# A change to a kernel

A Trainium2 kernel in Tile. Each change is traced through the code before it is run; then its result is given, and at the end why.

## The inputs

From the reference program:

~~~python
D_MODEL = 1024
BATCH = 1
SEQ = 1024
DEPTH = 1
CHUNK = 64
SUB = 16
N_SUB = CHUNK // SUB
EPS = 1e-6
A_HEADS = 8
A_DK = 128
A_KEY = A_HEADS * A_DK
A_DV = D_MODEL // A_HEADS
B_HEADS = 4
B_KEY = D_MODEL // 2
B_DK = B_KEY // B_HEADS
B_DV = D_MODEL // B_HEADS
B_RANK = 16
B_GATE_NORM = 16.0
C_HEADS = 8
C_DK = 128
C_KEY = C_HEADS * C_DK
C_DV = D_MODEL // C_HEADS
C_CONV = 4
C_QKV = 2 * C_KEY + D_MODEL
D_FF = 4 * D_MODEL
N_BRANCH = 3
SPLITS = (A_KEY, A_KEY, D_MODEL, D_MODEL,
          B_KEY, B_KEY, D_MODEL, B_RANK, D_MODEL,
          C_QKV, C_HEADS, C_HEADS, D_MODEL,
          N_BRANCH * D_MODEL)
N_IN = 2 * A_KEY + 2 * D_MODEL + 2 * B_KEY + 2 * D_MODEL + B_RANK + C_QKV + 2 * C_HEADS + D_MODEL + N_BRANCH * D_MODEL
_first_inputs = first_inputs
_narrow_inputs = first_inputs
D_MIX = D_MODEL
HEAD_DIM = 64
A_WIDTH = 3 * D_MIX // 8
A_HEADS_2 = A_WIDTH // HEAD_DIM
A_BLOCK = 128
B_WIDTH = 3 * D_MIX // 8
B_HEADS_2 = B_WIDTH // HEAD_DIM
def setup_inputs(seed=0):
    out = dict(first_inputs(seed))
    for name, value in second_inputs(seed + 1).items():
        if name != "x":
            out[name + "_2"] = value
    return out
def setup_inputs(seed=0):
    import zlib
    import numpy as np
    out = dict(_drawn_inputs(seed))
    spreads = {}
    factors = {'norm_mix_g_2': 8.0,
     'a_v_norm_g_2': 8.0,
     'a_spatial_w_2': 2.679,
     'a_spatial_b_2': 8.0,
     'b_conv_b_2': 8.0,
     'b_rg_w_2': 8.0,
     'b_rg_b_2': 64.0,
     'b_ig_w_2': 7.202,
     'b_ig_b_2': 64.0,
     'b_lambda_2': 4.785,
     'c_a_re_2': 64.0,
     'c_a_im_2': 39.048,
     'c_log_dt_2': 6.667,
     'c_b_re_2': 58.112,
     'c_b_im_2': 59.992,
     'c_c_re_2': 57.696,
     'c_c_im_2': 60.248,
     'c_glu_w_2': 7.092,
     'c_glu_b_2': 8.0,
     'mix_out_norm_g_2': 8.0,
     'norm_ffn_g_2': 8.0,
     'router_group_w_2': 4.708,
     'router_group_b_2': 8.0,
     'router_expert_w_2': 5.799,
     'router_expert_b_2': 64.0,
     'expert_w_gate_2': 4.708,
     'expert_w_up_2': 4.353,
     'expert_w_down_2': 4.366,
     'final_norm_g_2': 8.364}
    for name, (base, spread) in spreads.items():
        noise = np.random.default_rng([zlib.crc32(name.encode()), seed]).standard_normal(out[name].shape)
        drawn = base * np.exp(spread * noise) if base else spread * noise
        out[name] = jnp.asarray(drawn.astype(out[name].dtype))
    for name, factor in factors.items():
        out[name] = (out[name] * factor).astype(out[name].dtype)
    return out
~~~

## The kernel

This version passes the check below. Parts that the changes do not touch are left out, as marked.

~~~python
import math
from contextlib import ExitStack
import concourse.bass as bass
import concourse.tile as tile
from concourse import mybir
from concourse._compat import with_exitstack
import concourse._compat as _compat
def _quiet(msg, *args, **kwargs):
    pass
_compat.warn_once_per_call_stack = _quiet
_compat.log.warn_once_per_call_stack = _quiet
F32 = mybir.dt.float32
# ... lines 13 to 16 left out
OP = mybir.AluOpType
AX = mybir.AxisListType
PSUM = bass.MemoryType.PSUM
DRAM = bass.MemoryType.DRAM
POOL = mybir.EngineType.Pool
PE = mybir.EngineType.PE
T = 1024
D = 1024
NT = 8
EPS = 1e-6
PASSES = ((0, 0), (0, 1), (1, 0))
def bcast_rows(ap, n, parts=128):
    return bass.AP(tensor=ap.tensor, offset=ap.offset, ap=[[0, parts], [1, n]])
class Kern:
# ... lines 31 to 37 stand in the diff
        s.clk = 0.0
        s.cst = ctx.enter_context(tc.tile_pool(name="cst", bufs=1))
        s.dr = ctx.enter_context(tc.tile_pool(name="dr", bufs=1, space=DRAM))
        s.pp = ctx.enter_context(tc.tile_pool(name="pp", bufs=1, space=PSUM))
        s.consts()
    def emit(s, name, ap, view=None):
        if name in s.dbg:
            d = s.dbg[name]
            s.nc.sync.dma_start(view(d) if view else d, ap)
    def pool(s, name, side=None):
        return s.tc.tile_pool(name=name, bufs=1, side=side, reuse_waits="tile")
    def mm(s, out, a, b, start=True, stop=True, **kw):
        n, m = math.prod(b.shape[1:]), math.prod(a.shape[1:])
        s.clk += (max(n, 2 * m) if b.dtype == F32R else 4 * max(n, m)) / 2400.0
        return s.nc.tensor.matmul(out, a, b, start=start, stop=stop, **kw)
# ... lines 53 to 56 left out
        return s.pp.tile([128, 512], F32, name="pd", tag="pd", bufs=4)
    def psl(s):
        return s.pp.tile([128, 512], F32, name="pl", tag="pl", bufs=2)
    def pss(s):
        return s.pp.tile([128, 512], F32, name="ps", tag="ps", bufs=1)
    def pst(s):
        return s.pp.tile([128, 512], F32, name="pt", tag="pt", bufs=1)
    def consts(s):
        nc, cst = s.nc, s.cst
        with s.pool("cw") as w:
# ... lines 67 to 78 left out
            s.ident = cst.tile([128, 128], F32, name="ident")
            nc.vector.tensor_scalar(s.ident, dff, 0.0, None, op0=OP.is_equal)
            s.ge = cst.tile([128, 128], F32, name="ge")
            nc.vector.tensor_scalar(s.ge, dff, 0.0, None, op0=OP.is_ge)
            s.mneg = cst.tile([128, 128], F32, name="mneg")
            nc.vector.tensor_scalar(s.mneg, s.ge, 1.0, 1e30, op0=OP.subtract, op1=OP.mult)
            s.ones = cst.tile([128, 128], F32, name="ones")
            nc.vector.memset(s.ones, 1.0)
            s.gt = gt = cst.tile([128, 128], F32, name="gt")
            nc.vector.tensor_scalar(gt, dff, 0.0, None, op0=OP.is_gt)
            s.lev = {}
            for h in (1, 2, 4, 8, 16):
                a = w.tile([128, 128], F32, name="lva", bufs=2)
                nc.vector.scalar_tensor_tensor(a, xf, float(h), gt, op0=OP.is_ge, op1=OP.mult)
# ... lines 93 to 100 stand in the diff
        nc.gpsimd.tensor_tensor(out, out, s.mhalf[:, :n], op=OP.pow)
    def split(s, dst, src, n):
        s.nc.scalar.copy(dst[:, 0], src)
        s.nc.vector.tensor_sub(dst[:, 1], src, dst[:, 0].bitcast(F32))
    def piece(s, parts, k, at=None):
        raw = s.wp.tile([128, 512], F32, name="wr", tag="wr", bufs=2)
        off = 0
        for ap in parts:
            n = ap.shape[2]
            s.nc.sync.dma_start(raw.rearrange("p (k n) -> p k n", k=k)[:, :, off:off + n], ap)
# ... lines 111 to 115 left out
            w = wp.tile([128, 2, 512], F32R, name="wh", tag=tag, bufs=bufs)
        else:
            w = at
        rv = raw.rearrange("p (k n) -> p k n", k=k)[:, :, :off]
# ... lines 120 to 131 left out
    def g_dense_ch(s, hT, W, evac, ths=(0, 1), ns=(0, 1)):
        acc = {}
        for kp in range(4):
            for n in ns:
                for th in ths:
# ... lines 137 to 139 left out
                    for k in range(2):
                        for i, (a, b) in enumerate(PASSES):
                            s.mm(ps, W[kp][:, a, k, n * 128:(n + 1) * 128], hT[th][:, b, 2 * kp + k, :],
# ... lines 143 to 149 left out
    def g_dense_tok(s, hT, W, evac, tps=range(4)):
        acc = {}
        for kp in range(4):
            for tp in tps:
# ... lines 154 to 156 left out
                for j in range(2):
                    t = 2 * tp + j
                    for k in range(2):
                        for i, (a, b) in enumerate(PASSES):
                            s.mm(ps[:, j * 256:(j + 1) * 256],
# ... lines 162 to 176 left out
    def drive(s, blocks, queues):
        cur, state = None, [None] * len(queues)
        while True:
            best, moved = None, False
            for n, q in enumerate(queues):
                if state[n] is None:
                    if not q:
                        continue
                    state[n] = [q.pop(0), s.clk, None]
                st = state[n]
                if st[2] is not None:
                    if not st[2]():
                        continue
                    st[1:] = [max(st[1], s.clk), None]
                if st[1] > s.clk:
                    best = st[1] if best is None else min(best, st[1])
                    continue
                w = next(st[0], False)
                if w is False:
                    state[n] = None
                else:
                    st[1:] = [s.clk, w] if callable(w) else [s.clk + w, None]
                moved = True
                break
            if moved:
                continue
            if cur is None:
                for i, (ok, fn) in enumerate(blocks[:s.AHEAD]):
                    if ok is None or ok():
                        cur = fn()
                        blocks.pop(i)
                        break
            if cur is not None:
                if next(cur, False) is False:
                    cur = None
            elif best is not None:
                s.idle = getattr(s, "idle", 0) + best - s.clk
                s.clk = best
            else:
                assert not blocks and not any(state), "stuck"
                return
    def to_T(s, src, dst, t4):
        nc = s.nc
        for g in range(2):
            pt = s.psl()
# ... lines 222 to 229 left out
    def phase0(s, hT):
        nc, A = s.nc, s.A
# ... lines 232 to 234 left out
        def norm(t):
            xt = s.wc.tile([128, D], F32, name="xt", tag="wc", bufs=3)
            nc.sync.dma_start(xt, x[t])
            h = s.wc.tile([128, D], F32, name="h0", tag="ic", bufs=4)
# ... lines 239 to 252 left out
    def phase1(s):
        nc, tc, A = s.nc, s.tc, s.A
        O = s.OFF
        w_in = A["w_in"][0]
        yT_d = s.dr.tile([D, T], F32, name="yT_d")
        with ExitStack() as es:
            hp = es.enter_context(s.pool("hT1"))
            hT = [hp.tile([128, 2, 8, 512], F32R, name=f"hT{i}") for i in range(2)]
            s.wc = es.enter_context(s.pool("wc"))
            wk = es.enter_context(s.pool("wk"))
            s.wk = wk
            s.nb_d = s.dr.tile([32, 1024], F32, name="nb_d")
            s.yb_d = s.dr.tile([32, 1024], F32, name="yb_d")
            s.Y = s.wc.tile([128, 8, 128], F32, name="Y")
            nc.gpsimd.memset(s.Y, 0.0)
            s.x = s.phase0(hT)
            for t in range(4):
                next(s.x)
            s.params1()
            with tc.manual_schedule(engines={PE}):
                s.units(hT, w_in, yT_d)
        return yT_d
    def units(s, hT, w_in, yT_d):
# ... lines 276 to 282 stand in the diff
            return lambda: free[tag] >= n
        def flush(j):
            if {("A", 2 * j), ("A", 2 * j + 1), ("B", j), ("C", 2 * j), ("C", 2 * j + 1)} <= flag:
                QF.append(s.flush_y(j, yT_d))
        def gate(key, tag, off_g, off_m, onorm):
            def fn():
                free[tag] -= 1
                G = yield from s.gates(hT, w_in, off_g, off_m, onorm, tag, 2 if tag == "G" else 1)
                flag.add(key)
                s.Gs[key] = G
# ... lines 293 to 296 left out
        blocks = []
        def first():
            free["ic"] -= 2
            free["ia"] -= 3
            P = P0
            W1 = s.wcols(w_in, (O["c_q"], 128), (O["c_k"], 128),
                         at=(V0[:, 0], V0[:, 1], (s.wk, "wa", 2), (s.wk, "wa", 2)))
            W2 = s.wcols(w_in, (O["a_q"], 128), (O["a_f"], 128), at=(None, None, None, (s.wk, "G", 2)))
            outs, ev1 = s.conv_block((0, 8))
            qkf, ev2 = s.branch_a(0)
            n = 0
            for W, ev in ((W1, ev1), (W2, ev2)):
                for _ in s.g_dense_ch(hT, W, ev, ths=(0,)):
                    n += 1
                    if n % 8 == 6:
# ... lines 312 to 317 stand in the diff
            yield from s.g_dense_ch(hT, W2, ev2, ths=(1,))
            QA.append(s.gla(qkf, ("A", 0), 0, 0, 128, 0, 0.5, True, flush))
        blocks.append((None, first))
        for j in range(4):
            for hh in range(2):
                h = 2 * j + hh
                P = dict(h=h, j=j, hh=hh) if h else P0
                def cqk(P=P, h=h):
                    free["ic"] -= 2
                    W = s.wcols(w_in, (O["c_q"] + h * 128, 128), (O["c_k"] + h * 128, 128))
# ... lines 328 to 330 left out
                    QC.append(s.chain_c(P, flush))
                def cv(P=P, h=h):
                    free["ic"] -= 1
                    W = s.wcols(w_in, (O["c_v"] + h * 128, 128))
# ... lines 335 to 337 left out
                    flag.add(("cv", h))
                def aqf(h=h, j=j, hh=hh):
                    free["ia"] -= 3
                    W = s.wcols(w_in, (O["a_q"] + h * 128, 128), (O["a_f"] + h * 128, 128))
                    qkf, ev = s.branch_a(h)
                    yield from s.g_dense_ch(hT, W, ev)
                    QA.append(s.gla(qkf, ("A", h), j, hh * 128, 128, hh * 128, 0.5, True, flush))
                def v(j=j, off=O["a_i"], key="VA"):
                    free["V"] -= 1
                    s.V = yield from s.v_block(hT, w_in, off + j * 256)
                    flag.add((key, j))
                if h:
                    blocks.append((ready("ic", 2), cqk))
                blocks.append((ready("ic", 1), cv))
                if hh == 0:
                    blocks.append((ready("V", 1), v))
                if h:
                    blocks.append((ready("ia", 3), aqf))
                blocks += [gate(("GA", h), "G", O["a_g"] + h * 128, O["m"] + h * 128, on["hgrn_onorm"]),
                           gate(("GC", h), "Gc", O["c_g"] + h * 128, O["m"] + 2048 + h * 128,
                                on["gdn_onorm"])]
            def bqk(j=j):
# ... lines 360 to 372 stand in the diff
        wk = s.wk
        lg = wk.tile([128, 8], F32, name="lg")
        nc.scalar.dma_start(lg, A["hgrn_lb_logits"][0].rearrange("(h p) -> p h", p=128))
        e = wk.tile([128, 8], F32, name="lbe")
        nc.vector.tensor_sub(e, lg, lg)
        nc.scalar.activation(e, e, AF.Exp)
        r = wk.tile([128, 8], F32, name="lbr")
# ... lines 380 to 384 left out
        s.lb_half = cst.tile([128, 8], F32, name="lb_half")
        nc.vector.tensor_scalar(s.lb_half, lb, -0.5, 0.5, op0=OP.mult, op1=OP.add)
        s.lb_nhalf = cst.tile([128, 8], F32, name="lb_nhalf")
        nc.vector.tensor_scalar(s.lb_nhalf, lb, 0.5, -0.5, op0=OP.mult, op1=OP.add)
        s.lb_off = cst.tile([128, 8], F32, name="lb_off")
        nc.vector.tensor_add(s.lb_off, s.lb_half, lb)
        s.on = {}
        for n, w in (("hgrn_onorm", 128), ("gla_onorm", 256), ("gdn_onorm", 128)):
            t = cst.tile([128, w], F32, name=n)
            nc.scalar.dma_start(t, bcast_rows(A[n], w))
            s.on[n] = t
        s.gkb = cst.tile([128, 4], F32, name="gkb")
        nc.scalar.dma_start(s.gkb, A["gla_b_gk"][0].rearrange("(h p) -> p h", p=128))
        s.cw = cst.tile([128, 4, 24], F32, name="cw")
        for i in range(4):
            nc.scalar.dma_start(s.cw[:, i], A["gdn_conv"][0][i].rearrange("(c p) -> p c", p=128))
    def small1(s, hT, w_in):
        nc, A, cst, wk = s.nc, s.A, s.cst, s.wk
        O = s.OFF
        raw = s.wc.tile([128, 8, 32], F32, name="wsr", tag="be", bufs=1)
        v = w_in.rearrange("(k p) n -> p k n", p=128)
        nc.scalar.dma_start(raw[:, :, 0:16], v[:, :, O["b_gk"]:O["b_gk"] + 16])
        nc.scalar.dma_start(raw[:, :, 16:32], v[:, :, O["c_a"]:O["c_a"] + 16])
        ws = s.wc.tile([128, 2, 256], F32R, name="wss", tag="br", bufs=1)
        s.split(ws, raw.rearrange("p k n -> p (k n)"), 256)
        sm = s.wc.tile([32, T], F32, name="sm", tag="E", bufs=1)
        for th in range(2):
            ps = s.psl()
            for k in range(8):
                for i, (a, b) in enumerate(PASSES):
                    s.mm(ps[:32], ws[:, a, k * 32:(k + 1) * 32], hT[th][:, b, k, :],
# ... lines 416 to 440 stand in the diff
                                s.ident[:32, :32])
        ab = wk.tile([128, 2, 8, 8], F32, name="cab")
        pv = pt[:, :256].rearrange("p (c n) -> p c n", c=8)
        for i in range(2):
            nc.vector.tensor_copy(ab[:, i].rearrange("p h c -> p c h"), pv[:, :, 16 + 8 * i:24 + 8 * i])
        dtb = wk.tile([128, 2, 8], F32, name="dtb")
        nc.scalar.dma_start(dtb[:, 0], bcast_rows(A["gdn_dt_bias"], 8))
        nc.scalar.dma_start(dtb[:, 1], bcast_rows(A["gdn_a_log"], 8))
        ea = wk.tile([128, 8], F32, name="ea")
        nc.scalar.activation(ea, dtb[:, 1], AF.Exp)
        xa = wk.tile([128, 8, 8], F32, name="xa")
        nc.vector.tensor_add(xa, ab[:, 0], dtb[:, 0, :, None].to_broadcast([128, 8, 8]))
        u = wk.tile([128, 8, 8], F32, name="xu")
        nc.scalar.activation(u, xa, AF.Abs)
        nc.scalar.activation(u, u, AF.Exp, scale=-1.0)
        nc.scalar.activation(u, u, AF.Ln, bias=1.0)
        nc.vector.scalar_tensor_tensor(u, xa, 0.0, u, op0=OP.max, op1=OP.add)
        la = xa.rearrange("p h c -> p (h c)")
        nc.vector.scalar_tensor_tensor(la.rearrange("p (h c) -> p h c", h=8), u, -1.0,
                                       ea[:, :, None].to_broadcast([128, 8, 8]),
                                       op0=OP.mult, op1=OP.mult)
        s.beta = cst.tile([128, 64], F32, name="beta")
        nc.scalar.activation(s.beta, ab[:, 1].rearrange("p h c -> p (h c)"), AF.Tanh, scale=0.5)
# ... lines 464 to 466 left out
        s.mm(pb[:, :64], s.ge, la)
        s.mm(pb[:, 64:128], s.ones, la)
        s.bcol = cst.tile([128, 64], F32, name="bcol")
        nc.vector.tensor_copy(s.bcol, pb[:, :64])
        s.alast = cst.tile([128, 64], F32, name="alast")
        nc.scalar.activation(s.alast, pb[:, 64:128], AF.Exp)
        s.kds = cst.tile([128, 64], F32, name="kds")
        nc.vector.tensor_sub(s.kds, pb[:, 64:128], s.bcol)
        nc.scalar.activation(s.kds, s.kds, AF.Exp)
        s.nbe = cst.tile([128, 64], F32, name="nbe")
        nc.scalar.activation(s.nbe, s.bcol, AF.Exp)
        nc.vector.scalar_tensor_tensor(s.nbe, s.nbe, -1.0, s.beta, op0=OP.mult, op1=OP.mult)
        s.hbeta = cst.tile([128, 64], F32, name="hbeta")
        nc.vector.tensor_scalar(s.hbeta, s.beta, 0.5, None, op0=OP.mult)
        s.rows = s.dr.tile([2, 64, 128], F32, name="rows")
        yield 2.0
        pr = s.pst()
        s.tr(pr[:64, 0:128], s.bcol, s.ident)
        s.tr(pr[:64, 128:256], s.beta, s.ident)
        rw = s.wc.tile([64, 256], F32, name="rw", tag="oc", bufs=1)
# ... lines 487 to 494 stand in the diff
        W = s.wcols(w_in, (off_g, 128), (off_m, 128))
        ob = onorm[:, None, :].to_broadcast([128, 2, 128])
        def ev(tp, ps):
            t = wk.tile([128, 2, 256], F32, name="tg", tag="te", bufs=s.B_TE)
            nc.scalar.activation(t, ps, AF.Tanh, scale=0.5)
            nc.gpsimd.tensor_scalar(t[:, :, 128:], t[:, :, 128:], 1.0, None, op0=OP.add)
            nc.gpsimd.tensor_mul(t[:, :, 128:], t[:, :, 128:], ob)
            nc.vector.scalar_tensor_tensor(t[:, :, :128], t[:, :, :128], 1.0, ps[:, :, :128],
                                           op0=OP.add, op1=OP.mult)
            nc.vector.tensor_mul(G[:, 2 * tp:2 * tp + 2], t[:, :, :128], t[:, :, 128:])
        yield from s.g_dense_tok(hT, W, ev)
        return G
    def finish(s, y, po, cs, dv, G, gc, rho, osc, first):
        nc, wk = s.nc, s.wk
        n = len(cs)
        sq = wk.tile([128, 512], F32, name="osq", tag="tmp2", bufs=2)
# ... lines 511 to 524 left out
        tmp = None if first else wk.tile([128, 512], F32, name="oy", tag="tmp2", bufs=2)
        for i, c in enumerate(cs):
            dst = y[:, c, gc:gc + dv] if first else tmp[:, i * dv:(i + 1) * dv]
            for e in range(dv // 128):
                x = slice(e * 128, (e + 1) * 128)
                nc.vector.scalar_tensor_tensor(dst[:, x], pv[:, i, x], r[:, i:i + 1], G[e][:, c],
# ... lines 531 to 534 left out
    def gla(s, qkf, key, j, vc, dv, gc, osc, first, flush):
        nc, wk, flag, free = s.nc, s.wk, s.flag, s.free
        q, k, f = qkf
        AT = wk.tile([128, 8, 128], F32, name="AT", tag="wa", bufs=2)
        idb = s.ident[:, None, :].to_broadcast([128, 4, 128])
        yield 2.5
        for g in range(2):
            ps = s.psl()
            for c in range(4):
                x = slice((4 * g + c) * 128, (4 * g + c + 1) * 128)
                s.mm(ps[:, c * 128:(c + 1) * 128], k[:, x], q[:, x])
# ... lines 546 to 550 left out
        while h <= 64:
            if h <= 16:
                ps = s.psl()
                m = 64 // h
                for c in range(8):
                    x = slice(c * 128, (c + 1) * 128)
                    s.mm(ps[:, c * 64:(c + 1) * 64], k[:, x],
                         q[:, x].rearrange("p (b two h) -> p b two h", two=2, h=h)[:, :, 1])
                mb = s.lev[h].rearrange("p (b two h) -> p b two h", two=2, h=h)[:, None, :, 1]
                nc.vector.copy_predicated(
                    AT.rearrange("p c (b two h) -> p c b two h", two=2, h=h)[:, :, :, 1],
                    mb.to_broadcast([128, 8, m, h]),
                    ps.rearrange("p (c b h) -> p c b h", c=8, h=h))
            elif h == 32:
                ps = s.psl()
                for b in (0, 64):
                    for c in range(8):
                        o = c * 128 + b
                        s.mm(ps[b:b + 32, c * 32:(c + 1) * 32], k[:, o:o + 32], q[:, o + 32:o + 64],
# ... lines 570 to 572 left out
            else:
                ps = s.psl()
                for c in range(8):
                    s.mm(ps[:64, c * 64:(c + 1) * 64], k[:, c * 128:c * 128 + 64],
                         q[:, c * 128 + 64:(c + 1) * 128], tile_position=(0, 0))
                nc.vector.tensor_copy(AT[:64, :, 64:], ps[:64].rearrange("p (c i) -> p c i", c=8))
            nb = T // (2 * h)
# ... lines 580 to 582 left out
            t1 = tv[:, :, 1:2].to_broadcast([128, nb, h])
            t0 = tv[:, :, 0:1].to_broadcast([128, nb, h])
            nc.gpsimd.tensor_mul(kv[:, :, 0], kv[:, :, 0], t1)
            nc.vector.tensor_mul(qv[:, :, 1], qv[:, :, 1], t0)
            nt = wk.tile([128, nb], F32, name="tot", tag="tmp2" if h == 1 else f"tot{2 * h}",
# ... lines 588 to 593 left out
        for g in range(2):
            pt = s.psl()
# ... lines 596 to 599 left out
        if key[0] == "A":
            need = {("VA", j), ("G" + key[0], key[1])}
        else:
            need = {("VB", j), ("GB", j, 0), ("GB", j, 1)}
        yield lambda: need <= flag and (j == 0 or ("Y", j - 1) in flag)
        yield 1.5
        G = [s.Gs[x] for x in sorted(need) if x[0] != "VA" and x[0] != "VB"]
# ... lines 607 to 611 left out
        for c in range(8):
# ... lines 613 to 616 left out
            if c < 7:
                pk = s.psl()
                s.mm(pk[:, :dv], KT[:, c], v)
# ... lines 620 to 625 left out
            s.mm(o, AT[:, c], v, stop=(S is None))
            if S is not None:
                s.mm(o, q[:, c * 128:(c + 1) * 128], S, start=False)
            S = S2[:, :dv]
            if c % n == n - 1:
                s.finish(s.yacc[j], po, list(range(c - n + 1, c + 1)), dv, G, gc, None, osc, first)
# ... lines 632 to 634 left out
        free["ia"] += 3
        free["G"] += len(G)
        if key[0] == "B" or key[1] % 2:
            free["V"] += 1
        flag.add(key)
        flush(j)
    def v_block(s, hT, w_in, off):
        nc, wk = s.nc, s.wk
        V = wk.tile([128, 8, 256], F32, name="V", tag="V", bufs=1)
        W = s.wcols(w_in, (off, 256))
        yield from s.g_dense_tok(hT, W, lambda tp, ps: nc.scalar.copy(V[:, 2 * tp:2 * tp + 2], ps))
        return V
    def branch_a(s, h):
        nc, wk = s.nc, s.wk
        q = wk.tile([128, T], F32, name="aq", tag="ia", bufs=3)
        k = wk.tile([128, T], F32, name="ak", tag="ia", bufs=3)
        f = wk.tile([128, T], F32, name="af", tag="ia", bufs=3)
        def ev(n, th, ps):
            x = slice(th * 512, (th + 1) * 512)
            t = wk.tile([128, 512], F32, name="ta", tag="te", bufs=s.B_TE)
            nc.scalar.activation(t, ps, AF.Tanh, scale=0.5)
            if n == 0:
                nc.vector.scalar_tensor_tensor(q[:, x], t, 1.0, ps, op0=OP.add, op1=OP.mult)
            else:
                nc.scalar.activation(f[:, x], t, AF.Identity, scale=s.lb_half[:, h:h + 1],
                                     bias=s.lb_off[:, h:h + 1])
# ... lines 661 to 663 left out
    def branch_b(s, hT, w_in, j):
        nc, wk, O = s.nc, s.wk, s.OFF
        W = s.wcols(w_in, (O["b_q"] + j * 128, 128), (O["b_k"] + j * 128, 128))
        q = wk.tile([128, T], F32, name="bq", tag="ia", bufs=3)
        k = wk.tile([128, T], F32, name="bk", tag="ia", bufs=3)
        f = wk.tile([128, T], F32, name="bf", tag="ia", bufs=3)
        nc.scalar.dma_start(f, s.fB[j])
# ... lines 671 to 674 left out
    def flush_y(s, j, yT_d):
        nc, wk = s.nc, s.wk
        y = s.yacc[j]
        yield s.W_FL
        for n in range(2):
            for g in range(2):
                pt = s.psl()
# ... lines 682 to 688 left out
        s.flag.add(("Y", j))
    def conv_silu(s, R, ci, role):
        nc, wk = s.nc, s.wk
        acc = s.wc.tile([128, T], F32, name=f"cv_{role}", tag="ic", bufs=4)
        nc.scalar.activation(acc, R, AF.Copy, scale=s.cw[:, 3, ci:ci + 1])
        for i in range(1, 4):
            nc.vector.scalar_tensor_tensor(acc[:, i:], R[:, :T - i], s.cw[:, 3 - i, ci:ci + 1],
                                           acc[:, i:], op0=OP.mult, op1=OP.add)
        for th in range(2):
            x = slice(th * 512, (th + 1) * 512)
            t = wk.tile([128, 512], F32, name="ct", tag="te", bufs=s.B_TE)
            nc.scalar.activation(t, acc[:, x], AF.Tanh, scale=0.5)
            nc.vector.scalar_tensor_tensor(acc[:, x], t, 1.0, acc[:, x], op0=OP.add, op1=OP.mult)
        return acc
    def conv_block(s, cis):
        nc, wk = s.nc, s.wk
        outs = []
        R = {}
        def ev(n, th, ps):
            if th == 0:
                R[n] = s.wc.tile([128, T], F32, name="raw", tag="raw", bufs=s.B_RAW)
            nc.scalar.copy(R[n][:, th * 512:(th + 1) * 512], ps)
            if th == 1:
                outs.append(s.conv_silu(R[n], cis[n], n))
        return outs, ev
    def tok_ss(s, src, keep, ss):
        nc, wk = s.nc, s.wk
        for g in range(2):
# ... lines 717 to 719 left out
            sq = wk.tile([128, 512], F32, name="csq", tag="tmp2", bufs=2)
# ... lines 721 to 726 left out
    def prep_c(s, P):
        nc, wk = s.nc, s.wk
        h, q, k = P["h"], P["q"], P["k"]
        hc = slice(h * 8, h * 8 + 8)
        def bc(t):
            return t[:, hc, None].to_broadcast([128, 8, 128])
        br = s.wc.tile([128, 8, 128], F32, name="br", tag="br", bufs=1)
        nc.scalar.dma_start(br.rearrange("p c i -> p (c i)"), bcast_rows(s.rows[0, h * 8], T))
        be = s.wc.tile([128, 8, 128], F32, name="be", tag="be", bufs=1)
        nc.scalar.dma_start(be.rearrange("p c i -> p (c i)"), bcast_rows(s.rows[1, h * 8], T))
        E = s.wc.tile([128, 8, 128], F32, name="E", tag="E", bufs=1)
        nc.vector.tensor_sub(E, br, bc(s.bcol))
        nc.gpsimd.tensor_add(E, E, s.mneg[:, None, :].to_broadcast([128, 8, 128]))
        nc.scalar.activation(E, E, AF.Exp)
        nc.scalar.activation(br, br, AF.Exp)
        nc.gpsimd.tensor_mul(be, be, E)
        yield s.W_PC
        Kt = s.wc.tile([128, 8, 128], F32, name="Kt", tag="wc", bufs=3)
        ss = wk.tile([128, 8], F32, name="css", bufs=3)
        yield from s.tok_ss(k, Kt, ss)
        s.free["ic"] += 1
        rk = wk.tile([128, 8], F32, name="rk", bufs=2)
        s.rsqrt(rk, ss, 1.0, 4 * EPS, 8)
        nc.vector.tensor_mul(Kt, Kt, rk[:, :, None].to_broadcast([128, 8, 128]))
# ... lines 751 to 755 left out
        kT = s.wc.tile([128, T], F32, name="kT", tag="wc", bufs=3)
# ... lines 757 to 763 left out
        for dst, rhs in ((be, kT), (E, q)):
            for g in range(2):
                ps = s.pst()
                for c in range(4):
                    x = slice((4 * g + c) * 128, (4 * g + c + 1) * 128)
                    s.mm(ps[:, c * 128:(c + 1) * 128], kT[:, x], rhs[:, x])
# ... lines 770 to 777 left out
        P.update(Kt=Kt, kT=kT, N=be, Q=E)
    def prep_v(s, P):
        nc, wk = s.nc, s.wk
        h, v = P["h"], P["v"]
        P["B"] = B = s.wc.tile([128, 8, 128], F32, name="Bv", tag="wc", bufs=3)
        for g in range(2):
# ... lines 784 to 786 left out
            sc = s.hbeta[:, h * 8 + 4 * g:h * 8 + 4 * g + 4, None].to_broadcast([128, 4, 128])
            nc.vector.tensor_mul(B[:, 4 * g:4 * g + 4], pt.rearrange("p (c d) -> p c d", c=4), sc)
            yield s.W_T
        s.free["ic"] += 1
    def base_inverse(s):
        nc, wk = s.nc, s.wk
        nb = s.wc.tile([128, 32, 32], F32, name="nb", tag="br", bufs=1)
        for g in range(4):
            nc.scalar.dma_start(nb[32 * g:32 * g + 32].rearrange("p j i -> p (j i)"), s.nb_d)
        X = s.wc.tile([128, 8, 32], F32, name="Xt", bufs=1)
        pr = s.wc.tile([128, 8, 32], F32, name="prd", bufs=1)
# ... lines 798 to 801 left out
        for i in range(1, 32):
            nc.vector.tensor_mul(pr[:, :, :i], X[:, :, :i],
                                 nb[:, None, :i, i].to_broadcast([128, 8, i]))
# ... lines 805 to 808 left out
    def inverse(s, P):
        nc, wk = s.nc, s.wk
# ... lines 811 to 814 left out
        X = s.wc.tile([128, 8, 128], F32, name="X", tag="br", bufs=1)
# ... lines 816 to 824 left out
        Tm = s.wc.tile([128, 8, 64], F32, name="Tm", tag="oc", bufs=1)
        for a in (0, 64):
# ... lines 827 to 829 left out
            for c in range(8):
                s.mm(ps[xb, c * 32:(c + 1) * 32], N[xa, c, xb], X[xa, c, xa],
# ... lines 832 to 836 left out
            for c in range(8):
                s.mm(ps[xa, c * 32:(c + 1) * 32], Tm[xb, c, :32], Y[xb, c, xb],
# ... lines 839 to 842 left out
            if a == 0:
                ps = s.pst()
                for c in range(8):
                    s.mm(ps[xb, c * 32:(c + 1) * 32], Y[xb, c, xb], Tm[xb, c, :32],
# ... lines 847 to 851 left out
        ps = s.pst()
        for c in range(8):
            s.mm(ps[up, c * 64:(c + 1) * 64], N[lo, c, up], X[lo, c, lo],
# ... lines 855 to 857 left out
        ps = s.pst()
        for c in range(8):
            s.mm(ps[lo, c * 64:(c + 1) * 64], Tm[up, c], Y[up, c, up],
                 tile_position=(64, 0))
        nc.scalar.mul(Y[lo, :, up], ps[lo].rearrange("p (c i) -> p c i", c=8), -1.0)
        yield s.W_T
    def chain_c(s, P, flush):
        nc, wk, h, j, hh, flag = s.nc, s.wk, P["h"], P["j"], P["hh"], s.flag
        yield from s.prep_c(P)
        yield lambda: ("cv", h) in flag
        yield from s.prep_v(P)
        with s.tc.high_priority(s.PRC):
            s.base_inverse()
        yield s.W_BI
        it = s.inverse(P)
        while True:
            with s.tc.high_priority(s.PRC):
                w = next(it, None)
            if w is None:
                break
            yield w
        need = {("GC", h), ("A", h)}
        yield lambda: need <= flag
        S = None
        for c in range(8):
            x = slice(c * 128, (c + 1) * 128)
            if c % 4 == 0:
                oc = s.wc.tile([128, 512], F32, name="oc", tag="oc", bufs=1)
            pb = s.pst()
            pk, pv, pS, po = (pb[:, i * 128:(i + 1) * 128] for i in range(4))
            def mm(o, a, b, start=False, stop=True):
                s.mm(o, a, b, start=start, stop=stop, skip_group_check=True)
            if S is None:
                r = P["B"][:, c]
            else:
                mm(pk, P["kT"][:, x], S, True)
# ... lines 894 to 897 left out
                yield s.W_R
            mm(pv, s.Y[:, c], r, S is None)
# ... lines 900 to 903 left out
            mm(po, P["Q"][:, c], vn, stop=S is None)
            if S is not None:
                mm(po, P["q"][:, x], S)
            if c < 7:
                mm(pS, P["Kt"][:, c], vn)
# ... lines 909 to 915 left out
            with s.tc.high_priority(s.PRC):
                nc.scalar.copy(oc[:, (c % 4) * 128:(c % 4 + 1) * 128], po)
            S = S2
            if c % 4 == 3:
                s.finish(s.yacc[j], oc, list(range(c - 3, c + 1)), 128, [s.Gs["GC", h]], hh * 128,
                         P["rho"][:, c - 3:c + 1], 128.0 ** -0.5, False)
            yield s.W_H
        s.free["ic"] += 1
        s.free["Gc"] += 1
        flag.add(("C", h))
# ... lines 926 to 930 left out
    def residual(s, pool, row, x_src, x_dst, gpost, gnext, hT, t, hr=2):
# ... lines 932 to 945 left out
    def phase2(s, hp, yT_d, x1_d):
        nc, tc, A = s.nc, s.tc, s.A
        w = A["w_out"][0].rearrange("(k p) n -> p k n", p=128)
        yv = yT_d.rearrange("(k p) t -> p k t", p=128)
        hT = [None, None]
        with s.pool("pw") as pw, s.pool("p2") as pl:
            yT = [hp.tile([128, 2, 8, 512], F32R, name="yT", tag="hT", bufs=2) for _ in range(2)]
            W = []
            for k in range(8):
                for kw in {0: (0, 1, 2, 3), 4: (4, 5, 6, 7)}.get(k, ()):
                    W.append([s.piece([w[:, kw:kw + 1, nh * 512:(nh + 1) * 512]], 1,
# ... lines 957 to 979 left out
    def phase3(s, hp, hT, x1_d, x2_d):
        nc, tc, A = s.nc, s.tc, s.A
# ... lines 982 to 984 left out
        with s.pool("p3") as pl:
            acc = pl.tile([128, 8, D], F32, name="acc")
            ups = {}
            def expand(fb):
                U = ups[fb] = {}
                def ev(n, th, ps):
                    if th == 0:
                        U[n] = pl.tile([128, 2, T], F32R, name="uT", tag="uT", bufs=s.LATE * 2)
# ... lines 993 to 998 left out
                s.dense_ch(hT, s.wcols(up, (fb * 256, 256)), ev)
            def contract(fbs, P, t, nh):
                ps = s.psd()
                n = 0
                for fb, p in zip(fbs, P):
                    for k in range(2):
                        for a, b in PASSES:
                            nc.tensor.matmul(ps, ups[fb][k][:, a, t * 128:(t + 1) * 128], p[k][:, b, 0, :],
# ... lines 1007 to 1014 left out
            def rows(fb, nh, at=None):
                return [s.piece([dv[:, 2 * fb + k:2 * fb + k + 1, nh * 512:(nh + 1) * 512]], 1, at)
                        for k in range(2)]
            for fb in range(16 - s.LATE):
                expand(fb)
                for nh in range(2):
                    P = rows(fb, nh)
                    for t in range(8):
                        contract([fb], [P], t, nh)
                if fb == 1:
# ... lines 1025 to 1027 left out
            for fb in late:
                expand(fb)
            with s.pool("p3b") as pb:
                gp = s.gain(pb, "ln_mlp_post")
                gn = s.gain(pb, "norm_mix_g_2")
                P = [[rows(fb, nh, (pb, "wd", 4 * s.LATE - 2) if nh == 0 or fb < 15 else None)
                      for fb in late] for nh in range(2)]
# ... lines 1035 to 1049 left out
    def s5_tables(s, pl):
        nc, A, cst = s.nc, s.A, s.cst
# ... lines 1052 to 1057 left out
        V.tensor_copy(src[:, 2], ldt[:, :, None].to_broadcast([8, 2, 64]))
        pt = s.pst()
# ... lines 1060 to 1064 left out
        are, aim, dt = k[:, 0], k[:, 1], k[:, 2]
        ex, th, sn, sh, em, c1, den, fr, fi, t, t2 = (k[:, i] for i in range(3, 14))
        nc.scalar.activation(dt, dt, AF.Exp)
        V.tensor_mul(ex, are, dt)
        V.tensor_mul(th, aim, dt)
        V.tensor_scalar(t, th, 0.15915494309189535, None, op0=OP.mult)
# ... lines 1071 to 1076 left out
        nc.scalar.activation(sh, th, AF.Sin, scale=0.5)
        nc.scalar.activation(em, ex, AF.Tanh, scale=0.5)
        nc.scalar.activation(t, ex, AF.Exp)
        V.scalar_tensor_tensor(em, t, 1.0, em, op0=OP.add, op1=OP.mult)
        s.r8 = cst.tile([128, 8], F32, name="r8")
        nc.scalar.activation(s.r8, ex, AF.Exp, scale=8.0)
        V.tensor_mul(c1, sh, sh)
        V.tensor_scalar(c1, c1, -2.0, None, op0=OP.mult)
        P = pl.tile([128, 2, 9, 8], F32, name="s5P")
# ... lines 1086 to 1106 left out
        for n in (1, 2, 4):
            lo, hi = slice(1, n + 1), slice(n + 1, 2 * n + 1)
            bc = [P[:, i, n:n + 1].to_broadcast([128, n, 8]) for i in range(2)]
# ... lines 1110 to 1116 left out
        s.cmul(B[:, 2], B[:, 3], B[:, 0], B[:, 1], fr[:, :, None].to_broadcast([128, 8, 16]),
               fi[:, :, None].to_broadcast([128, 8, 16]),
# ... lines 1119 to 1124 left out
        pt = s.pst()
# ... lines 1126 to 1132 left out
        for q in range(8):
            pw = [P[:, i, :, q:q + 1].to_broadcast([128, 9, 16]) for i in range(2)]
            cb = [C[:, i, q:q + 1].to_broadcast([128, 9, 16]) for i in range(2)]
            s.cmul(CP[:, 0, q], CP[:, 1, q], pw[0], pw[1], cb[0], cb[1],
                   tmp[:, :144].rearrange("p (a c) -> p a c", a=9))
            pw = [P[:, i, :8, q:q + 1].to_broadcast([128, 8, 16]) for i in range(2)]
            bb = [B[:, 2 + i, q:q + 1].to_broadcast([128, 8, 16]) for i in range(2)]
# ... lines 1140 to 1142 left out
        s.v_d = s.dr.tile([128, 2, 8, 144], F32, name="v_d")
        nc.scalar.dma_start(s.v_d, CP.rearrange("p a q t c -> p a q (t c)"))
        s.wt_d = s.dr.tile([128, 2, 8, 128], F32, name="wt_d")
# ... lines 1146 to 1154 left out
        s.k_d = s.dr.tile([16, 16, 128], F32, name="k_d")
        kt = pl.tile([16, 16, 128], F32, name="s5K")
        for g4 in range(4):
            ps = s.psl()
# ... lines 1159 to 1190 left out
        while n < 128:
            bc = [u[:, cur, i, :, None].to_broadcast([128, 8, n]) for i in range(2)]
# ... lines 1193 to 1196 left out
        s.z_d = s.dr.tile([128, 2, 8, 128], F32, name="z_d")
        nc.scalar.dma_start(s.z_d, Z)
    def phase4(s, hp, hT, x2_d, x3_d, hn_d, next_pools):
        nc, tc, A = s.nc, s.tc, s.A
# ... lines 1201 to 1203 left out
        def t4(name):
            return pl.tile([128, T], F32, name=name, tag="q4", bufs=17)
# ... lines 1206 to 1224 left out
        nc.scalar.activation(z[:, 0], lam, AF.Abs)
        nc.scalar.activation(z[:, 0], z[:, 0], AF.Exp, scale=-1.0)
# ... lines 1227 to 1238 left out
        gw = pl.tile([128, 2, 3, 128], F32, name="gwd")
        nc.gpsimd.memset(gw, 0.0)
        for i, n in enumerate(("b_rg_w_2", "b_ig_w_2")):
            for e in range(2):
                nc.scalar.dma_start(gw[e * 64:(e + 1) * 64, i, :, e * 64:(e + 1) * 64],
# ... lines 1244 to 1263 left out
        hs = [s.rglru(pl, t4, bx[m], m, cw, cb, rgb, igb, m4, gw) for m in range(2)]
        s.dense_ch(hT, s.wcols(w, (1024, 256)), ev_b(2))
        hs.append(s.rglru(pl, t4, bx[2], 2, cw, cb, rgb, igb, m4, gw))
        s.dense_ch(hT, s.wcols(w, (1280, 256)), ev_b(4))
        for m in range(3):
            nc.vector.tensor_mul(hs[m], hs[m], bg[m])
            yB.append(hs[m])
# ... lines 1271 to 1312 left out
        for m in range(3):
            u = uv[3 + m]
            for g in range(2):
                ps = s.psl()
# ... lines 1317 to 1322 left out
                nc.vector.tensor_add(t, ps.rearrange("p (b i) -> p b i", b=4),
                                     bs[:, m:m + 1].to_broadcast([128, 4, 128]))
                uu = u[:, g * 512:(g + 1) * 512]
                nc.vector.tensor_mul(uu, uu, t.rearrange("p b i -> p (b i)"))
            yA.append(u)
        return s.project(hp, t4, e9, yA, yB, yC, x2_d, x3_d, hn_d, next_pools)
    def rglru(s, pl, t4, x, m, cw, cb, rgb, igb, m4, gw):
# ... lines 1330 to 1337 left out
        for th in range(2):
# ... lines 1339 to 1466 left out
    def project(s, hp, t4, e9, yA, yB, yC, x2_d, x3_d, hn_d, next_pools):
        nc, tc, A, pl = s.nc, s.tc, s.A, s.p4
# ... lines 1469 to 1472 left out
        wr = pl.tile([128, 8, 20], F32, name="wr")
# ... lines 1474 to 1509 left out
        def add(o, ps, r, t):
            with tc.high_priority(s.PRI):
                V.scalar_tensor_tensor(o, ps, r[:, t:t + 1], o, op0=OP.mult, op1=OP.add)
# ... lines 1513 to 1539 left out
        for k in range(3):
            for nh in range(2):
                raw = s.wp.tile([128, 512], F32, name="wr", tag="wr", bufs=2)
# ... lines 1543 to 1617 left out
    def route(s, lg, lo, hi, tl):
# ... lines 1619 to 1632 left out
        G = lg[:, lo:hi, 0:4]
# ... lines 1634 to 1637 left out
        gw = tl("gw2", n)
        V.tensor_reduce(gw, ge, axis=AX.X, op=OP.add)
# ... lines 1640 to 1661 left out
        ps = s.pss()
# ... lines 1663 to 1702 left out
        if hi == 8:
# ... lines 1704 to 1708 left out
            s.ia = s.mo.tile([128, 128], I32, name="ia")
# ... lines 1710 to 1717 left out
    def load(s, n, after=None):
        A, P = s.A, s.parts
# ... lines 1720 to 1735 left out
    def weight(s, e, i):
        P = s.parts[6 * e:6 * e + 6]
# ... lines 1738 to 1741 left out
    def moe(s, hn_d, y_d):
        nc, tc, A = s.nc, s.tc, s.A
        V = nc.vector
        with s.pool("me") as pl:
# ... lines 1746 to 1773 left out
            def body(e, xTs, blocks, pre, tail):
                nb = len(blocks)
                P = [[s.psd(), s.psd()] for _ in range(nb)]
# ... lines 1777 to 1877 left out
        nc, tc, A = s.nc, s.tc, s.A
# ... lines 1879 to 1954 left out
~~~

## The check

Each version is built for the chip and then run in the instruction-level simulator with its race detector on. The run must end, and the outputs must be finite and agree with the reference within bounds. A version can fail by a data race, a semaphore race, a deadlock, NaN or inf, wrong values, a read of memory that it has not written, or a refusal by the build. The simulator fills memory that was never written with NaN and refuses most reads of bytes that still belong to an earlier tile. Tile gives a tile its slot at its first write; tiles of one tag take their slots in the order in which the code first writes them, while other ready work may be reordered; a deadlock over slots is found when the kernel is built.

## Change 1, to the kernel above

~~~diff
--- before.py
+++ after.py
@@ -31,7 +31,7 @@
     PRI, PRC = 4000, 8000
     AHEAD = 6
     W_Q0, W_LV, W_S, W_FI, W_T, W_H, W_BI = 3.0, 2.2, 1.0, 4.5, 1.3, 1.0, 40.0
-    W_FL, W_PC, W_R = 12.0, 14.0, 1.0
+    W_FL, W_PC, W_R, W_FB = 12.0, 14.0, 1.0, 8.0
     B_RAW, B_TE, LATE, B_RW, ROUTE, EARLY = 2, 2, 2, (10, 4), 6, 6
     def __init__(s, ctx, tc, A, out, dbg):
         s.ctx, s.tc, s.nc, s.A, s.out, s.dbg = ctx, tc, tc.nc, A, out, dbg or {}
@@ -93,8 +93,9 @@
                 m = cst.tile([128, 128], mybir.dt.uint8, name=f"lv{h}")
                 nc.vector.scalar_tensor_tensor(m, xf, float(2 * h), a, op0=OP.is_lt, op1=OP.mult)
                 s.lev[h] = m
-        s.mhalf = cst.tile([128, 16], F32, name="mhalf")
-        nc.vector.memset(s.mhalf, -0.5)
+        s.mhalf = cst.tile([128, 17], F32, name="mhalf")
+        nc.vector.memset(s.mhalf[:, :16], -0.5)
+        nc.vector.memset(s.mhalf[:, 16:], -1.0 / 16.0)
     def rsqrt(s, out, in_, scale, eps, n):
         nc = s.nc
         nc.vector.tensor_scalar(out, in_, scale, eps, op0=OP.mult, op1=OP.add)
@@ -276,7 +277,7 @@
         O = s.OFF
         free = s.free = dict(ic=4, ia=3, G=2, Gc=1, V=1)
         s.flag = flag = set()
-        QC, QF, QA = [], [], []
+        QC, QF, QA, QB = [], [], [], []
         s.yacc = {}
         on = s.on
         def ready(tag, n):
@@ -312,6 +313,7 @@
                         next(s.x)
                     yield
             QC.append(s.small1(hT, w_in))
+            QB.append(s.decay_b())
             yield from s.g_dense_ch(hT, W1, ev1, ths=(1,))
             P["q"], P["k"] = outs
             QC.append(s.chain_c(P, flush))
@@ -360,13 +362,13 @@
                 free["ia"] -= 3
                 qkf = yield from s.branch_b(hT, w_in, j)
                 QA.append(s.gla(qkf, ("B", j), j, 0, 256, 0, 128.0 ** -0.5, False, flush))
-            blocks.append((lambda: free["ia"] >= 3 and "small1" in flag, bqk))
+            blocks.append((lambda: free["ia"] >= 3 and "fB" in flag, bqk))
             for e in range(2):
                 blocks.append(gate(("GB", j, e), "G", O["b_g"] + j * 256 + e * 128,
                                    O["m"] + 1024 + j * 256 + e * 128,
                                    on["gla_onorm"][:, e * 128:(e + 1) * 128]))
             blocks.append((ready("V", 1), lambda v=v, j=j: v(j, O["b_v"], "VB")))
-        s.drive(blocks, [QC, QF, QA])
+        s.drive(blocks, [QC, QF, QA, QB])
         print("CLK", s.clk, "IDLE", s.idle)
     def params1(s):
         nc, A, cst = s.nc, s.A, s.cst
@@ -416,25 +418,8 @@
                          start=(k == 0 and i == 0), stop=(k == 7 and i == 2))
             yield 0.0
             nc.vector.tensor_copy(sm[:, th * 512:(th + 1) * 512], ps[:32])
-        gw = s.wc.tile([16, 512], F32, name="gw", tag="oc", bufs=1)
-        nc.scalar.dma_start(gw, A["gla_w_gk"][0])
-        s.fB = s.dr.tile([4, 128, T], F32, name="fB")
-        yield 3.0
-        for h in range(4):
-            f = s.wc.tile([128, T], F32, name="fb", tag="raw", bufs=s.B_RAW)
-            for th in range(2):
-                ps = s.psl()
-                s.mm(ps, gw[:, h * 128:(h + 1) * 128], sm[:16, th * 512:(th + 1) * 512])
-                ab = wk.tile([128, 512], F32, name="gab", tag="tmp2", bufs=2)
-                nc.scalar.activation(ab, ps, AF.Abs, bias=s.gkb[:, h:h + 1])
-                nc.scalar.activation(ab, ab, AF.Exp, scale=-1.0)
-                nc.scalar.activation(ab, ab, AF.Ln, bias=1.0)
-                mn = wk.tile([128, 512], F32, name="gmn", tag="tmp2", bufs=2)
-                nc.vector.tensor_scalar(mn, ps, s.gkb[:, h:h + 1], 0.0, op0=OP.add, op1=OP.min)
-                nc.vector.tensor_sub(mn, mn, ab)
-                nc.scalar.activation(f[:, th * 512:(th + 1) * 512], mn, AF.Exp, scale=1.0 / 16.0)
-                yield 4.0
-            nc.scalar.dma_start(s.fB[h], f)
+        s.sm = sm
+        yield 2.0
         pt = s.pst()
         for c in range(8):
             s.tr(pt[:, c * 32:(c + 1) * 32], sm[:, c * 128:(c + 1) * 128],
@@ -487,8 +472,30 @@
         nc.vector.tensor_copy(rw, pr[:64, :256])
         for i in range(2):
             nc.scalar.dma_start(s.rows[i], rw[:, i * 128:(i + 1) * 128])
-        s.flag.add("small1")
         yield 4.0
+    def decay_b(s):
+        nc, A, wk = s.nc, s.A, s.wk
+        gw = s.wc.tile([16, 512], F32, name="gw", tag="oc", bufs=1)
+        nc.scalar.dma_start(gw, A["gla_w_gk"][0])
+        s.fB = s.dr.tile([4, 128, T], F32, name="fB")
+        yield 3.0
+        for h in range(4):
+            f = s.wc.tile([128, T], F32, name="fb", tag="raw", bufs=s.B_RAW)
+            for th in range(2):
+                ps = s.psl()
+                s.mm(ps, gw[:, h * 128:(h + 1) * 128], s.sm[:16, th * 512:(th + 1) * 512])
+                ab = wk.tile([128, 512], F32, name="gab", tag="tmp2", bufs=2)
+                nc.scalar.activation(ab, ps, AF.Abs, bias=s.gkb[:, h:h + 1])
+                nc.scalar.activation(ab, ab, AF.Exp, scale=-1.0)
+                nc.gpsimd.tensor_scalar(ab, ab, 1.0, None, op0=OP.add)
+                nc.gpsimd.tensor_tensor(ab, ab, s.mhalf[:, 16:17].to_broadcast([128, 512]), op=OP.pow)
+                mn = wk.tile([128, 512], F32, name="gmn", tag="tmp2", bufs=2)
+                nc.vector.tensor_scalar(mn, ps, s.gkb[:, h:h + 1], 0.0, op0=OP.add, op1=OP.min)
+                nc.scalar.activation(mn, mn, AF.Exp, scale=1.0 / 16.0)
+                nc.gpsimd.tensor_mul(f[:, th * 512:(th + 1) * 512], mn, ab)
+                yield s.W_FB
+            nc.scalar.dma_start(s.fB[h], f)
+        s.flag.add("fB")
     def gates(s, hT, w_in, off_g, off_m, onorm, tag="G", bufs=2):
         nc, wk = s.nc, s.wk
         G = wk.tile([128, 8, 128], F32, name="G", tag=tag, bufs=bufs)
~~~

### Trace

1. The hunks in order.
   - Constants: `W_FB = 8.0` is added.
   - `consts`: `s.mhalf` grows to [128, 17]. Columns 0 to 15 get -0.5 and column 16 gets -1/16.
   - `units`: a list `QB` is added, handed to `drive` as a fourth queue.
   - `first`: `QB.append(s.decay_b())` follows `QC.append(s.small1(...))`.
   - `bqk`: its guard becomes `"fB" in flag`.
   - `small1`: the fB loop leaves; `s.sm = sm` and `yield 2.0` come in. `sm` is tag "E", bufs=1. `flag.add("small1")` goes.
   - `decay_b`: the moved loop, with `gw` (tag "oc", bufs=1), `fb` (tag "raw"), `psl`, `gab` and `gmn` (tag "tmp2"), and the logarithm replaced by a power on GpSimd.

2. `mhalf`. `rsqrt` reads `s.mhalf[:, :n]`; the printed call has n=8, inside the 16 columns of -0.5. Column 16 is written in `consts` before any reader. The broadcast gives it a zero free step, and GpSimd operands `ab`, `mn`, `f` and `mhalf` are all SBUF. `ps` in PSUM is read only by ScalarE and VectorE, so the Trainium skill's ban on PSUM for GpSimd is kept. Closed.

3. Arithmetic. The old value was exp((min(x,0) - ln(1+e^-|x|))/16). The new one is exp(min(x,0)/16) · (1+e^-|x|)^(-1/16), the same number. The base lies in [1, 2], so the power is finite. `mn` is overwritten in place by `activation(mn, mn, AF.Exp, scale=1/16)` before the product. Closed.

4. Is `s.sm` set before `decay_b` reads it? Both generators are appended before `first` next yields. `drive` scans QC at n=0 first. The first two resumptions of `small1` end in `yield 0.0`, so `st[1] > s.clk` is false and QC runs again at once. The third does the last copy, sets `s.sm` and yields 2.0. Call that clock t0. Only then does n=3 run `decay_b` to `yield 3.0`. The first read of `s.sm` is about t0+3. Closed.

5. The guard of `bqk`. `"fB"` is added after the DMA for h=3, so `branch_b` reads `s.fB` after its writes in code order, and Tile tracks them. The old flag "small1" has no other printed reader. Closed.

6. Tag "oc" now. First writes in code order: `gw` by its DMA at about t0, then `rw` by `nc.vector.tensor_copy(rw, pr[:64, :256])` in `small1`. Formerly all eight matmuls on `gw` came before `rw` in the code. How many now? `small1` after t0 yields 2.0, possibly more in left-out lines, then 2.0 before `pr = s.pst()`. So `rw` is coded some 4 to 10 clock units after t0. `decay_b` reads `gw` at about t0+3, then each `yield s.W_FB` adds 8.0 plus a matmul of 4·512/2400 = 0.85. The eight reads fall near 3, 12, 21, 30, 39, 47, 56 and 65. Thus six or seven reads of `gw` are coded after `rw`. With bufs=1 the release of `gw` depends on all its accessors, so the copy to `rw` waits for the eighth decay matmul.

7. Tag "E", the same question. `sm` holds its single slot, and `prep_c` writes `E` by `nc.vector.tensor_sub(E, br, bc(s.bcol))`. `E` waits for the release of `sm`, again the eighth decay matmul. Formerly `chain_c` followed `small1` in QC, so `sm` was finished with. The move to a separate queue removed that order.

8. A late slot is only a delay unless the matmul waited for stands behind something blocked. PE runs under `tc.manual_schedule(engines={PE})`, so its order is the code's order, and the skill states that matmuls start and complete in program order. Which PE instruction before the eighth decay matmul needs `rw` or `E`?
   - `pr` is a `pst` tile, bufs=1. Its reader is the copy to `rw`. While that copy waits, `pr` is not released, so any later `pst` user on PE cannot write.
   - The next printed `pst` user is in `prep_c`: `ps = s.pst()` then `s.mm(ps[:, c * 128:...], kT[:, x], rhs[:, x])`.
   - Independently, `br` and `be` are loaded from `s.rows`, which is written from `rw`.

9. When is that `pst` matmul coded? `chain_c` is appended after W1 with ths=(1,): 2 column groups × 8 k × 3 passes × 512/2400 is about 10.2. Adding the matmul time of `small1` and of the decay steps, it begins near t0+15. `yield s.W_PC` adds 14, giving about t0+29. Then come the `tok_ss` groups and the build of `kT`, with several pieces left out. The printed step waits there are `W_T`-sized, 1.3, with at most about 0.85 of PE time per group of four transposes. Six to eight such steps give up to about 12 to 18, hence t0+41 to t0+47, and up to t0+50 with some overshoot. Block pieces run only when no queue is ready and add an overshoot to QC and QB alike.

10. The comparison: at t0+41 to 50 `decay_b` has coded five or six matmuls, and the eighth is due near t0+65 or later. QC is also scanned before QB. So the `pst` matmul of `prep_c` precedes the eighth decay matmul in PE order. Hidden yields could narrow the gap, but would have to add some 15 units to close it. If left-out lines of `tok_ss` use `pst`, the block comes earlier still.

11. The cycle: the PE matmul into `pst` waits for the release of `pr`; `pr` waits for the copy to `rw`; the copy waits for the slot of `gw`; `gw` waits for the eighth decay matmul; that matmul stands behind the `pst` matmul on PE. VectorE reordering cannot break it, since every edge is a slot or the fixed PE order. `E` with `sm` supplies a second such cycle through `be` and the evacuation of that `pst` tile, if the hidden evacuation works on `dst` as `P.update(..., N=be, Q=E)` suggests.

12. Other places. `fb` shares "raw", bufs=2, with the conv inputs; `f` and a conv `R` can interleave, each needing a later PE half, but two slots let one of each live together. Three at once would wait, a lesser risk than step 11. The "tmp2" tiles of `decay_b` have all accessors within one step. `s.fB` in DRAM has its own tile.

13. Weighing: a race or stale read is not shown, since Tile holds the new tile until the old is released. That same holding makes the cycle. The arithmetic and operand checks closed. The forecast is a deadlock over slots, found at the build, with the clock estimate of step 9 as the remaining doubt.

Verdict before the run: it deadlocks (chance of passing: 9 in 100).

### Result

The version deadlocked.

~~~text
DeadlockException: Deadlock detected!
Tile prd_2931 (needed by I-2932, InstMemset from kernel.py::805) is waiting for a slot of tag 'prd' (without tag= or offset=, a tile's tag is its name) of pool 'wc' (bufs=1); all of that tag's slots are held by prd_1272.
Tile rw_717 (needed by I-718, InstTensorCopy from kernel.py::472) is waiting for a slot of tag 'oc' of pool 'wc' (bufs=1); all of that tag's slots are held by gw_570.
Tile wh_1034 (needed by I-1035, InstTensorCopy from kernel.py::123) is waiting for a slot of tag 'wh' (without tag= or offset=, a tile's tag is its name) of pool 'wp' (bufs=3); all of that tag's slots are held by wh_1029, wh_810, wh_815.
Tile pt_884 (needed by I-885, InstMatmult from kernel.py::55) is waiting for a slot of tag 'pt' (without tag= or offset=, a tile's tag is its name) of pool 'pp' (bufs=1); all of that tag's slots are held by pt_714.
Tile wr_1042 (needed by I-1043, InstDMACopy from kernel.py::111) is waiting for a slot of tag 'wr' (without tag= or offset=, a tile's tag is its name) of pool 'wp' (bufs=2); all of that tag's slots are held by wr_1032, wr_1037.
If the tiles on a line above must be live at the same time, raise bufs= for their tag or give some of them another tag.
  line 1957, in kernel: with tile.TileContext(nc) as tc:
~~~

## Trying a fix

Steps 6 to 11 found it: `rw_717` waits for 'oc', held by `gw_570`; `pt_884` waits for `pt_714`. Short-lived `rw` fits "tmp2". Step 7's `sm` needs storage outside "E", here "Gc", reserved until decay ends; `inverse` must wait before its "oc" tile.

~~~diff
--- before.py
+++ after.py
@@ -276,5 +276,5 @@
     def units(s, hT, w_in, yT_d):
         O = s.OFF
-        free = s.free = dict(ic=4, ia=3, G=2, Gc=1, V=1)
+        free = s.free = dict(ic=4, ia=3, G=2, Gc=0, V=1)
         s.flag = flag = set()
         QC, QF, QA, QB = [], [], [], []
@@ -410,5 +410,5 @@
         ws = s.wc.tile([128, 2, 256], F32R, name="wss", tag="br", bufs=1)
         s.split(ws, raw.rearrange("p k n -> p (k n)"), 256)
-        sm = s.wc.tile([32, T], F32, name="sm", tag="E", bufs=1)
+        sm = wk.tile([32, T], F32, name="sm", tag="Gc", bufs=1)
         for th in range(2):
             ps = s.psl()
@@ -469,5 +469,5 @@
         s.tr(pr[:64, 0:128], s.bcol, s.ident)
         s.tr(pr[:64, 128:256], s.beta, s.ident)
-        rw = s.wc.tile([64, 256], F32, name="rw", tag="oc", bufs=1)
+        rw = wk.tile([64, 256], F32, name="rw", tag="tmp2", bufs=2)
         nc.vector.tensor_copy(rw, pr[:64, :256])
         for i in range(2):
@@ -496,4 +496,5 @@
                 yield s.W_FB
             nc.scalar.dma_start(s.fB[h], f)
+        s.free["Gc"] += 1
         s.flag.add("fB")
     def gates(s, hT, w_in, off_g, off_m, onorm, tag="G", bufs=2):
@@ -877,4 +878,5 @@
             s.base_inverse()
         yield s.W_BI
+        yield lambda: "fB" in flag
         it = s.inverse(P)
         while True:
~~~

`rw` no longer waits for `gw`, so `pr` can be released, and `E` no longer waits for `sm`. The "Gc" slot is 4 KiB per partition, exactly the size of `sm`, and `rw` is smaller than a "tmp2" slot, so no space is added. Delaying the first "Gc" gate could change the block order. "raw", where `f` meets the conv inputs and can hold "tmp2" tiles, is the main remaining risk, with left-out users of these tags behind it. Chance of passing: 77 in 100.

The patched version passed the check.

The run confirms that the patched lines pass; the patched version was not run on a chip. It cures the order over "oc". That `sm` had to leave "E" is inferred: the message shows no wait for "E", and no run tested that hunk alone. That `Gc=0` can hold back the first "Gc" gate rests on left-out lines of `gate`. Given up would be overlap, if that gate were otherwise reached before the end of `decay_b`. The new wait before `inverse` guards the order over "oc", but by the estimate of step 9, with `W_BI` at 40.0 in between, `decay_b` has ended by then; no run showed that "must" holds for it.

## Why change 1 failed

The rule comes from the text of the check and the message: a tile takes its slot at first write, in code order per tag, and waits for the old tile's release. PE keeps the order of the code, so a release that needs a matmul must not stand behind a PE write that waits for it. In the kernel before the change, the decay loop finished inside `small1` before `rw` and `chain_c`.

On a chip. The build stops while the instructions are being ordered, so no program exists and nothing reaches a chip.

The trace in hindsight. The forecast was right. Step 6 decided it, with steps 8 and 11 closing the ring over "oc" and "pt". Two side claims do not hold. Step 9 calls the printed waits there `W_T`-sized, yet no `yield s.W_T` is printed in `prep_c` or `tok_ss`; the printed ones are in `prep_v` and `inverse`. Step 12 counts one conv `R` beside `f`, yet `ev` of `conv_block` takes `R[0]` and `R[1]` at th=0, so both "raw" slots are taken before `decay_b` starts and the first `f` has to wait for one of them. Recounted: 48 matmuls give 10.24; reads of `gw` fall at 3 to about 65; five or six precede t0+41 to 50. Steps 9 and 10 rested on left-out lines. `pt_884` comes from a line outside `mm`, likely `tr`, so the block probably came at a transpose, the earlier case that step 10 allowed. The second cycle, `E` behind `sm`, is not in the message and was not run alone; the patched version has moved `sm` to "Gc". The "raw" sharing of step 12 stays in the patched version, which passed.

To carry over. When work is moved from one generator into a parallel queue, list each tag whose slots its tiles share with the work that now runs beside it. For each slot, check that every matmul that the release of the earlier tile needs is coded before any PE instruction that depends, through data or through another slot, on the tile that takes the slot next.
